# A change to a kernel

A Trainium2 kernel in raw Bass. Each change is traced through the code before it is run; then its result is given, and at the end why.

## The inputs

From the reference program:

~~~python
D_MODEL = 1024
BATCH = 1
SEQ = 512
DEPTH = 2
DEC_BATCH = 8
DEC_SEQ = 8
PAST_LEN = 4096
PAGE_SIZE = 128
N_A_LAYERS = DEPTH // 2
N_B_LAYERS = DEPTH - N_A_LAYERS
D_RNN = D_MODEL
RG_BLOCKS = 8
RG_BLOCK_W = D_RNN // RG_BLOCKS
CONV_W = 4
RG_C = 8.0
HEAD_DIM = 64
N_HEADS = D_MODEL // HEAD_DIM
N_KV_HEADS = 4
GROUP = N_HEADS // N_KV_HEADS
WINDOW = 128
ROPE_THETA = 10000.0
N_KEYS = 128
N_EXPERTS = N_KEYS * N_KEYS
PEER_HEADS = 8
PEER_TOPK = 16
D_KEY = 256
PEER_CHUNK = 128
EPS = 1e-6
kernel_name = 'yoco_rglru_swa_sink_peer_step'
_drawn_inputs = setup_inputs
def setup_inputs(seed: int = 0) -> dict:
    key = jax.random.key(seed)
    ks = jax.random.split(key, 32)
    f32 = jnp.float32
    def nrm(k, shape, scale):
        return jax.random.normal(k, shape, f32) * scale
    def gain(k, shape):
        return 1.0 + 0.02 * jax.random.normal(k, shape, f32)
    na, nb = N_A_LAYERS, N_B_LAYERS
    a0 = jax.random.uniform(ks[10], (na, D_RNN), f32, 0.9, 0.999)
    return {
        'x_prompt': nrm(ks[0], (BATCH, SEQ, D_MODEL), 1.0),
        'x_sample': nrm(ks[1], (DEC_BATCH, DEC_SEQ, D_MODEL), 1.0),
        'state_conv': nrm(ks[2], (na, DEC_BATCH, CONV_W - 1, D_RNN), 1.0),
        'state_h': nrm(ks[3], (na, DEC_BATCH, D_RNN), 0.5),
        'cache_k': nrm(ks[4], (DEC_BATCH, WINDOW, N_KV_HEADS, HEAD_DIM), 1.0),
        'cache_v': nrm(ks[5], (DEC_BATCH, WINDOW, N_KV_HEADS, HEAD_DIM), 1.0),
        'rg_norm': gain(ks[6], (na, D_MODEL)),
        'rg_w_in': nrm(ks[7], (na, D_MODEL, 2 * D_RNN), D_MODEL ** -0.5),
        'rg_conv_w': nrm(ks[8], (na, CONV_W, D_RNN), CONV_W ** -0.5),
        'rg_conv_b': nrm(ks[9], (na, D_RNN), 0.02),
        'rg_wa': nrm(ks[11], (na, RG_BLOCKS, RG_BLOCK_W, RG_BLOCK_W), RG_BLOCK_W ** -0.5),
        'rg_ba': nrm(ks[12], (na, D_RNN), 0.02),
        'rg_wx': nrm(ks[13], (na, RG_BLOCKS, RG_BLOCK_W, RG_BLOCK_W), RG_BLOCK_W ** -0.5),
        'rg_bx': nrm(ks[14], (na, D_RNN), 0.02),
        'rg_lambda': jnp.log(a0) - jnp.log1p(-a0),
        'rg_w_out': nrm(ks[15], (na, D_RNN, D_MODEL), D_RNN ** -0.5),
        'kv_norm': gain(ks[16], (D_MODEL,)),
        'w_kv': nrm(ks[17], (D_MODEL, 2 * N_KV_HEADS * HEAD_DIM), D_MODEL ** -0.5),
        'attn_norm': gain(ks[18], (nb, D_MODEL)),
        'w_q': nrm(ks[19], (nb, D_MODEL, N_HEADS * HEAD_DIM), D_MODEL ** -0.5),
        'sinks': nrm(ks[20], (nb, N_HEADS), 1.0),
        'w_o': nrm(ks[21], (nb, N_HEADS * HEAD_DIM, D_MODEL), (N_HEADS * HEAD_DIM) ** -0.5),
        'ffn_norm': gain(ks[22], (DEPTH, D_MODEL)),
        'peer_wq': nrm(ks[23], (DEPTH, D_MODEL, PEER_HEADS * D_KEY), D_MODEL ** -0.5),
        'peer_subkeys': nrm(ks[24], (DEPTH, 2, N_KEYS, D_KEY // 2), (D_KEY // 2) ** -0.5),
        'peer_u': nrm(ks[25], (DEPTH, N_EXPERTS, D_MODEL), D_MODEL ** -0.5),
        'peer_v': nrm(ks[26], (DEPTH, N_EXPERTS, D_MODEL), 0.1),
        'final_norm': gain(ks[27], (D_MODEL,)),
    }
def setup_inputs(seed=0):
    import zlib
    import numpy as np
    out = dict(_drawn_inputs(seed))
    spreads = {}
    factors = {'rg_ba': 8.0,
     'rg_bx': 7.859,
     'kv_norm': 2.856,
     'attn_norm': 8.0,
     'sinks': 12.006,
     'ffn_norm': 5.47,
     'final_norm': 9.624}
    for name, (base, spread) in spreads.items():
        noise = np.random.default_rng([zlib.crc32(name.encode()), seed]).standard_normal(out[name].shape)
        drawn = base * np.exp(spread * noise) if base else spread * noise
        out[name] = __import__('jax').numpy.asarray(drawn.astype(out[name].dtype))
    for name, factor in factors.items():
        out[name] = (out[name] * factor).astype(out[name].dtype)
    return out
~~~

## The kernel

This version passes the check below. Parts that the changes do not touch are left out, as marked.

~~~python
from contextlib import ExitStack
import concourse.bass as bass
from concourse import mybir
F32 = mybir.dt.float32
F32R = mybir.dt.float32r
U32 = mybir.dt.uint32
ALU = mybir.AluOpType
ACT = mybir.ActivationFunctionType
X = mybir.AxisListType.X
P = 128
D = 1024
NC = D // P
TP, NB, TS = 512, 8, 8
T = TP + NB * TS
H2 = T // 2
TT = -(-T // P)
CW = 4
# ... lines 18 to 20 left out
NQB = TP // WIN
# ... lines 22 to 27 left out
NA = KEYS * DN // TP
SMP = NB * TS
# ... lines 30 to 42 left out
C_N = C_MS + WIN + TS
(N_RG, N_F0, N_KV, N_AT, N_F1, N_FIN) = (NC * i for i in range(6))
P_CW = 6 * NC
P_CB = P_CW + CW * NC
P_BA = P_CB + NC
P_BX = P_BA + NC
P_LAM = P_BX + NC
P_H0 = P_LAM + NC
P_SINK = P_H0 + NC * NB
P_SKS = P_SINK + NH
P_SK = P_SKS + 1
P_N = P_SK + 4 * KEYS
W_IN, W_A, W_X, W_OUT, W_PQ0, W_K, W_Q, W_O, W_PQ1, W_N = 0, 16, 17, 18, 26, 42, 44, 52, 60, 76
D_IN, D_A, D_X, D_OUT, D_PQ0, D_K, D_Q, D_O, D_PQ1, D_N = 0, 16, 24, 32, 40, 56, 58, 66, 74, 90
def tiles_made(w):
    if w < W_A:
        return w + 1
# ... lines 60 to 65 stand in the diff
EXP_S, EXP_T = 12, (22, 34, 54)
TURN_T = (32, 52, 66)
GROUP0, GROUPS_PER_TILE = 53, 1.4
SCR = 4
EARLY, LATE = (0, 1, 3), 2
HOTS = 24
GE = 8
PHID0_AT, PHID1_AT = 64, 4
KEPT = 8
DOTS_UP = 193
def turned_tile(n):
    return (n - KEPT) % KEYS
def groups_of(m):
    lo = min(int(max(0, m - GROUP0) * GROUPS_PER_TILE), DN // 4)
    hi = min(int(max(0, m + 1 - GROUP0) * GROUPS_PER_TILE), DN // 4)
    return range(lo, hi)
def gathers_by(m):
    if m < 7:
        n = 0
    elif m < 9:
        n = 4 * (m - 6)
    elif m < GROUP0:
# ... lines 88 to 102 left out
        self.eng, self.sem, self.n = eng, sem, 0
# ... lines 104 to 108 left out
class Span:
    def __init__(self, nc, at, end):
        self.nc, self.at, self.end = nc, at, end
    def take(self, name, shape, dt=F32):
        size = 4
        for n in shape[1:]:
            size *= n
        t = self.nc.alloc_sbuf_tensor_at(name, shape, dt, offset=self.at, align_bytes=32)
        self.at += -(-size // 32) * 32
        assert self.at <= self.end, (name, self.at, self.end)
        return t
SB_LO, SB_HI = 16512, 229344
def decoder(nc, xin, consts, params, wts, wv, stconv, kcT, kc, vc, uT, u, v,
            yT, convP, hOut, kNew, vNewP, vNewS, kKeep, vKeep, convS, gate_dram, s_dram):
    with ExitStack() as ctx:
        sems = {}
        def sem(name):
            if name not in sems:
                sems[name] = ctx.enter_context(nc.semaphore(name))
            return sems[name]
        ps = ctx.enter_context(nc.psum_tensor("ps", [P, 8, 512], F32))
        base = Span(nc, SB_LO, SB_HI)
        xT = base.take("xT", [P, NC, T])
        cst = base.take("cst", [P, C_COS])
        prm = base.take("prm", [P, P_N])
# ... lines 134 to 139 stand in the diff
        high = base.take("high", [P, 3, NC, P], F32R)
        x_at = base.at
        xh = base.take("xh", [P, NC, T], F32R)
        xl = base.take("xl", [P, NC, T], F32R)
        xn_at = base.at
        xn = base.take("xn", [P, NC, T])
        free_at = base.at
        ident = cst[:, C_ID:C_ID + P]
        iota = cst[:, C_IOTA:C_IOTA + P]
        fold = cst[:, C_FOLD:C_FOLD + SMP]
        st = Span(nc, x_at, xn_at)
        ig = st.take("ig", [P, NC, T])
        dec = st.take("dec", [P, NC, T])
        st = Span(nc, free_at, SB_HI)
        gate = st.take("gate", [P, NC, T])
        xpre = st.take("xpre", [P, NC, TP + CW - 1])
        xpreS = st.take("xpreS", [P, NC, NB, TS + CW - 1])
        xc = st.take("xc", [P, NC, T])
# ... lines 158 to 164 stand in the diff
        vc_sb = st.take("vc_sb", [P, NB, NKV * HD])
        st = Span(nc, free_at, SB_HI)
        atc = st.take("atc", [P, C_N - C_COS])
        qR = st.take("qR", [HD, NH, T])
        kR = st.take("kR", [HD, NKV, T])
        qS = st.take("qS", [HD, NB, NH, TS])
        vtok = st.take("vtok", [P, TT, NKV * HD])
        rot_at = st.at
        rot = st.take("rot", [P, 2, T])
        rc = st.take("rc", [P, 2, T])
        wv_at = st.at
        wv_sb = st.take("wv_sb", [P, NC, NKV * HD])
        st = Span(nc, rot_at, wv_at)
        pss = st.take("pss", [P, NB, WIN + TS])
        pssT = st.take("pssT", [P, NB, P])
        st = Span(nc, wv_at, SB_HI)
        pssN = st.take("pssN", [TS, NB, P])
# ... lines 182 to 184 left out
        st = Span(nc, free_at, SB_HI)
# ... lines 186 to 193 left out
        top_at = st.at
# ... lines 195 to 204 left out
        gblk_at = st.at
        gblk = st.take("gblk", [P, 2, KEYS, GB])
        st = Span(nc, top_at, gblk_at)
        hotA = st.take("hotA", [P, HOTS, KEYS])
        hotB = st.take("hotB", [P, HOTS, KEYS])
        gt = Span(nc, top_at, gblk_at).take("gt", [P, 2, NGB, GE * GB])
        st = Span(nc, gblk_at, SB_HI)
# ... lines 212 to 216 left out
        st = Span(nc, gblk_at, SB_HI)
        hh = st.take("hh", [P, 3, DN], F32R)
        hl = st.take("hl", [P, 3, DN], F32R)
        more_at = st.at
        raw2 = st.take("raw2", [P, 4, NC, P])
        low2 = Span(nc, more_at, SB_HI).take("low2", [P, 4, NC, P], F32R)
        rowsA = Span(nc, xn_at, free_at).take("rowsA", [P, ROWS // 2, D])
        st = Span(nc, x_at, xn_at)
        ytok = st.take("ytok", [P, ND, D])
        accS0 = st.take("accS0", [P, D])
        accS1 = st.take("accS1", [P, D])
        def row_slot(k):
            r = k % ROWS
            return rowsB[:, r] if r < ROWS // 2 else rowsA[:, r - ROWS // 2]
        def tile_raw(m):
            return raw2[:, m % 8] if m >= KEYS and m % 8 < 4 else raw[:, m % 4]
        def tile_low(m):
            return low2[:, m % 8] if m >= KEYS and m % 8 < 4 else low[:, m % 4]
        def halves(lo):
            return ps[:, lo:lo + 2, 0:H2]
        def two(ap):
            return ap.rearrange("p (h t) -> p h t", h=2)
# ... lines 239 to 245 stand in the diff
        s_pairs = s_dram.rearrange("l a p n -> l (a p n)").rearrange("l (g p n) -> l g p n", p=P, n=2 * DN)
        XS0, XS1, YC = 2, 4, (2, 4, 0)
        ACC, SCS, TURN, IOTA = 6, 6, 6, 7
        iotaP = ps[:, IOTA, 0:KEYS]
        keyP = ps[:, IOTA, KEYS:KEYS + 2 * PH * TOPK]
        sbP = ps[:, IOTA, KEYS + 2 * PH * TOPK:]
        block = ctx.enter_context(nc.Block())
        @block.sync
        def _(spq):
            for h in range(2):
                spq.dma_start(xT[:, 4 * h:4 * h + 4], xin[:, 4 * h:4 * h + 4]).then_inc(sem(f"x_loaded{h}"), 16)
# ... lines 257 to 264 stand in the diff
            def experts(l):
                w_end, d_end = (W_K, W_N)[l], (D_K, D_N)[l]
                def load_gates(g):
                    spq.dma_start(gt[:, g % 2], gate_dram[l].rearrange("b p (g n) -> p b g n", n=GE * GB)
                                  [:, :, turned_tile(g * GE) // GE]
                                  ).then_inc(sem(f"gt_loaded{g % 2}"), 16)
                def load_hidden(q):
                    spq.dma_start(sring[:, q % 4].rearrange("p a t -> p (a t)"), s_pairs[l, turned_tile(2 * q) // 2]
                                  ).then_inc(sem(f"s_loaded{q % 4}"), 16)
                def load_v(n):
                    spq.dma_start(tile_raw(KEYS + n), v_tiles[l, turned_tile(n)].rearrange("e (c d) -> e c d", c=NC)
                                  ).then_inc(sem(f"v_loaded{n % 8}"), 16)
                for m in range(KEYS):
                    if m < 2:
                        spq.wait_ge(sem("w_split"), splits_made(w_end - 2 + m))
                    elif m < 4:
                        spq.wait_ge(sem("tile_done"), d_end - 3 + m)
# ... lines 282 to 291 left out
                    spq.wait_ge(sem("mm_done"), after("mm_done", l, KEYS - 3 + q))
                    load_v(q + 4)
                    if q == 0:
                        load_gates(1)
                for n in range(8, KEYS):
                    j = n - 8
                    spq.wait_ge(sem("mm_done"), after("mm_done", l, KEYS + j + 1))
                    load_v(n)
                    if j % 2 == 0:
                        if j < KEPT:
                            spq.wait_ge(sem(f"s_stored{j // 2}"), 16 * (l + 1) * (KEYS - KEPT) // 8)
                        spq.wait_ge(sem("h_split"), after("h_split", l, j + 2))
                        load_hidden(j // 2 + 4)
                    if j % GE == GE - 4 and j // GE + 2 < KEYS // GE:
                        spq.wait_ge(sem("h_mul"), after("h_mul", l, j + 4))
                        load_gates(j // GE + 2)
# ... lines 308 to 321 stand in the diff
            spq.dma_start(wv_sb[:, :, :], wv).then_inc(sem("wv_loaded"), 16)
            load_weights(W_K, W_Q + 2)
            spq.wait_ge(sem("v_ready"), 1)
            spq.dma_start(vNewP, vtok[:, NQB - 1]).then_inc(sem("out_done"), 16)
            spq.dma_start(vNewS, vtok[0:NB * TS, NQB]).then_inc(sem("out_done"), 16)
            spq.wait_ge(sem("k_ready"), 2)
            spq.dma_start(kNew, kR[:, :, TP - WIN:T]).then_inc(sem("out_done"), 16)
            load_weights(W_Q + 2, W_O + 2)
            spq.wait_ge(sem("tile_done"), D_O)
            for b in range(NB):
                spq.dma_start(vnew[:, b], vtok[b * TS:(b + 1) * TS, NQB]).then_inc(sem("vnew_loaded"), 16)
            spq.dma_start(kc_sb[:, :, :, :], kcT).then_inc(sem("kc_loaded"), 16)
            spq.dma_start(vc_sb[:, :, :], vc).then_inc(sem("vc_loaded"), 16)
            load_weights(W_O + 2, W_N)
            experts(1)
            spq.wait_ge(sem("y_ready"), NC)
            spq.dma_start(yT, xn[:, :, :]).then_inc(sem("out_done"), 16)
            spq.wait_ge(sem("states_out"), 48)
            spq.wait_ge(sem("out_done"), 16 * 4)
        @block.gpsimd
        def _(pool):
            pool.memset(ones[:, :], 1.0).then_inc(sem("ones_ready"), 1)
            pool.memset(xpre[:, :, 0:CW - 1], 0.0).then_inc(sem("pad_ready"), 1)
            pool.dma_start(xpreS[:, :, :, 0:CW - 1].rearrange("p c b k -> p (c b) k"), stconv
                           ).then_inc(sem("st_loaded"), 16)
            def split_weights(lo, hi):
# ... lines 348 to 371 stand in the diff
                                       ).then_inc(sem("w_split"), 1)
            def gather(l, k):
                if k == 0:
                    pool.wait_ge(sem("picked"), after("picked", l, 1))
                elif k == S0:
                    pool.wait_ge(sem("picked"), after("picked", l, 2))
                if k == ROWS // 2:
                    pool.wait_ge(sem("xs_done"), after("xs_done", l, 1))
                if k >= ROWS:
                    pool.wait_ge(sem("row_used"), after("row_used", l, k - ROWS + 1))
                c = k % (S0 + S1)
                pool.indirect_dma_start(
                    out=row_slot(k), out_offset=None, in_=u if k < S0 + S1 else v,
                    in_offset=bass.IndirectOffsetOnAxis(ap=pick[:, c:c + 1], axis=0)
                ).then_inc(sem(f"row_loaded{k % ROWS}"), 16)
            def experts(l):
                k = 0
                for m in range(KEYS):
                    pool.wait_ge(sem("hi_ready"), after("hi_ready", l, m + 1))
                    pool.tensor_tensor(low[:, m % 4], raw[:, m % 4], high[:, (m + 2) % 3].bitcast(F32),
                                       ALU.subtract).then_inc(sem("lo_ready"), 1)
# ... lines 393 to 398 left out
            for l, (lo, hi) in enumerate(((0, W_K), (W_K, W_N))):
                split_weights(lo, hi)
                experts(l)
            pool.wait_ge(sem("kept"), 32)
        @block.scalar
        def _(act):
            def square(s):
                if s:
                    act.wait_ge(sem("x_ready"), s)
                    act.wait_ge(sem("tile_done"), (0, D_PQ0, D_K, D_PQ1, D_N)[s])
                for c in range(NC):
                    if not s and c % 4 == 0:
                        act.wait_ge(sem(f"x_loaded{c // 4}"), 16)
                    act.activation(xn[:, c], xT[:, c], ACT.Square).then_inc(sem("sq_ready"), 1)
                if s in (1, 3):
                    high_weight((0, 1)[s // 3], 0)
                    high_weight((0, 1)[s // 3], 1)
                act.wait_ge(sem("ms_ready"), s + 1)
# ... lines 417 to 423 stand in the diff
                for c in range(NC):
                    act.wait_ge(sem("x_whole"), k * NC + c + 1)
                    act.activation(xh[:, c], xn[:, c], ACT.Copy).then_inc(sem("xh_ready"), 1)
            def rg_lru():
                square(0)
                act.activation(sp[:, 0], prm[:, P_LAM:P_LAM + NC], ACT.Exp, scale=-1.0
                               ).then_inc(sem("softplus_step"), 1)
                split_x(X_IN)
                act.wait_ge(sem("softplus_step"), 2)
                act.activation(sp[:, 2], sp[:, 1], ACT.Ln).then_inc(sem("softplus_step"), 1)
                for f in range(NC):
                    act.wait_ge(sem("tile_done"), D_IN + f + 1)
                    act.activation(two(gate[:, f]), halves(dbank(f)), ACT.Gelu_apprx_tanh
                                   ).then_inc(sem("d_free"), 1)
                act.wait_ge(sem("pad_ready"), 1)
                act.wait_ge(sem("st_loaded"), 16)
                for f in range(NC):
                    d = D_IN + NC + f
                    b = dbank(d)
                    act.wait_ge(sem("tile_done"), d + 1)
                    act.activation(xpre[:, f, CW - 1:CW - 1 + H2], ps[:, b, 0:H2], ACT.Copy)
                    act.activation(xpre[:, f, CW - 1 + H2:CW - 1 + TP], ps[:, b + 1, 0:TP - H2], ACT.Copy
                                   ).then_inc(sem("pre_copied"), 1)
                    act.activation(xpreS[:, f, :, CW - 1:],
                                   ps[:, b + 1, TP - H2:H2].rearrange("p (b s) -> p b s", b=NB),
                                   ACT.Copy).then_inc(sem("d_free"), 1)
                for k, (d0, dst, bias) in enumerate(((D_A, rg, P_BA), (D_X, ig, P_BX))):
                    for f in range(NC):
                        act.wait_ge(sem("tile_done"), d0 + f + 1)
                        act.activation(two(dst[:, f]), halves(dbank(d0 + f)), ACT.Sigmoid,
                                       bias=prm[:, bias + f:bias + f + 1]).then_inc(sem("d_free"), 1)
                act.wait_ge(sem("d_free"), D_OUT)
# ... lines 456 to 466 left out
                split_x(X_OUT)
            def queries(l):
                d0 = (D_PQ0, D_PQ1)[l]
# ... lines 470 to 476 left out
                for f in range(2 * PH):
                    act.wait_ge(sem("tile_done"), d0 + f + 1)
# ... lines 479 to 485 left out
                    act.activation(two(qT[:, f % 6]), halves(dbank(d0 + f)), ACT.Copy).then_inc(sem("d_free"), 1)
# ... lines 487 to 490 left out
            def high_tile(l, m):
# ... lines 492 to 497 left out
                elif m:
                    act.wait_ge(sem("tile_done"), (D_K, D_N)[l] - 2 + m)
                act.activation(high[:, (m + 2) % 3], tile_raw(m), ACT.Copy).then_inc(sem("hi_ready"), 1)
# ... lines 501 to 579 left out
            def rope_shift(first_tile, n):
                for f in range(n):
                    d = first_tile + f
                    act.wait_ge(sem("tile_done"), d + 1)
                    if d - D_K >= 2:
                        act.wait_ge(sem("roped"), d - D_K - 1)
                    for q in range(4):
                        src = 32 * (q ^ 1)
                        ins = act.activation(two(rot[32 * q:32 * q + 32, d % 2]),
                                             ps[src:src + 32, dbank(d):dbank(d) + 2, 0:H2], ACT.Copy)
                    ins.then_inc(sem("rot_ready"), 1)
            def attention():
# ... lines 592 to 595 left out
                act.activation(vtok[0:NB * TS, 4], ps[0:NB * TS, 6, 0:NKV * HD], ACT.Copy
                               ).then_inc(sem("v_ready"), 1)
                act.wait_ge(sem("tile_done"), D_Q)
# ... lines 599 to 622 left out
                act.activation(pssN[:, :, :].rearrange("p (b j) k -> p b (j k)", b=2), ps[0:TS, 6:8, :],
# ... lines 624 to 638 left out
        def _(dve):
# ... lines 640 to 647 left out
            def low_half(k, c):
                dve.wait_ge(sem("xh_ready"), k * NC + c + 1)
                dve.tensor_tensor(xl[:, c], xn[:, c], xh[:, c].bitcast(F32), ALU.subtract
                                  ).then_inc(sem("xl_ready"), 1)
# ... lines 652 to 659 left out
            def add_residual(d0):
                for f in range(NC):
                    dve.wait_ge(sem("tile_done"), d0 + f + 1)
                    dve.tensor_tensor(two(xT[:, f]), two(xT[:, f]), halves(dbank(d0 + f)), ALU.add
                                      ).then_inc(sem("d_free"), 1)
            def rg_lru():
# ... lines 666 to 684 left out
                for f in range(NC):
                    dve.wait_ge(sem("pre_copied"), f + 1)
                    dve.wait_ge(sem("d_free"), D_IN + NC + f + 1)
                    outs = (xc[:, f, 0:TP], xc[:, f, TP:T].rearrange("p (b s) -> p b s", b=NB))
                    def tap(k):
                        return (xpre[:, f, k:k + TP], xpreS[:, f, :, k:k + TS])
                    for k in range(CW):
                        w = prm[:, P_CW + k * NC + f:P_CW + k * NC + f + 1]
                        for o, i in zip(outs, tap(k)):
# ... lines 694 to 698 left out
                            if k < CW - 1:
                                chain.did(ins)
                        if k < CW - 1:
                            chain.settle()
                    ins.then_inc(sem("xc_ready"), 1)
                for f in range(NC):
                    dve.wait_ge(sem("d_free"), D_X + f + 1)
# ... lines 706 to 710 left out
                starts = dec[:, :, TP:T].rearrange("p c (b s) -> p c b s", b=NB)[:, :, :, 0]
                bstarts = ig[:, :, TP:T].rearrange("p c (b s) -> p c b s", b=NB)[:, :, :, 0]
# ... lines 713 to 722 left out
                for f in range(NC + lag):
                    if f < NC:
                        dve.wait_ge(sem("mult_ready"), f + 1)
                        chain.did(dve.tensor_tensor(ig[:, f], ig[:, f], rg[:, f], ALU.mult))
                    if f >= lag:
                        low_half(X_OUT, f - lag)
                    if f < NC:
                        chain.settle()
                        chain.did(dve.tensor_tensor(bstarts[:, f], bstarts[:, f], ah0[:, f], ALU.add))
                        chain.settle()
                        dve.tensor_tensor_scan(rg[:, f], dec[:, f], ig[:, f], 0.0, ALU.mult, ALU.add
                                               ).then_inc(sem("scanned"), 1)
                dve.wait_ge(sem("scanned"), NC)
                chain.did(dve.tensor_copy(hlast[:, :, 0:1], rg[:, :, TP - 1:TP]))
                dve.tensor_copy(hlast[:, :, 1:1 + NB],
                                rg[:, :, TP:T].rearrange("p c (b s) -> p c b s", b=NB)[:, :, :, TS - 1]
# ... lines 739 to 745 stand in the diff
                dve.wait_ge(sem("sc_copied"), after("sc_copied", l, j + 1))
                for i, t in enumerate(EARLY):
                    chain.did(dve.max(sv[:, t, j, 0:8], b[:, i]))
                chain.settle()
                for i, t in enumerate(EARLY):
                    chain.did(dve.max_index(si[:, t, j, 0:8], sv[:, t, j, 0:8], b[:, i]))
                    chain.did(dve.match_replace(sc2[:, i], sv[:, t, j, 0:8], b[:, i], BIG))
                chain.settle()
                dve.memset(mark[:, :], 0.0).then_inc(sem("sc_read"), 1)
                for i, t in enumerate(EARLY):
                    chain.did(dve.max(sv[:, t, j, 8:16], sc2[:, i]))
                chain.settle()
                for i, t in enumerate(EARLY):
                    chain.did(dve.max_index(si[:, t, j, 8:16], sv[:, t, j, 8:16], sc2[:, i]))
            def stage1_late(js):
# ... lines 761 to 764 left out
                for i, j in enumerate(js):
# ... lines 766 to 768 left out
                for i, j in enumerate(js):
                    chain.did(dve.max(sv[:, LATE, j, 8:16], sc2[:, i]))
                chain.settle()
                for i, j in enumerate(js):
                    chain.did(dve.max_index(si[:, LATE, j, 8:16], sv[:, LATE, j, 8:16], sc2[:, i]))
                chain.settle()
            def stage1_samples(l, q):
                def scores(a):
                    return ps[:, SCS, a * KEYS:(a + 1) * KEYS]
                best, at = svS[:, 2 * q:2 * q + 2], siS[:, 2 * q:2 * q + 2]
# ... lines 779 to 782 left out
                for a in range(2):
                    chain.did(dve.max_index(at[:, a, 0:8], best[:, a, 0:8], scores(a)))
# ... lines 785 to 790 left out
                for a in range(2):
                    chain.did(dve.max_index(at[:, a, 8:16], best[:, a, 8:16], scS2[:, a]))
                chain.settle()
            def experts(l):
                rows_done = 0
                def dots(n):
                    nonlocal rows_done
                    for k in range(rows_done, min(rows_done + n, GATH)):
# ... lines 799 to 816 left out
                        elif c in (0, S0):
# ... lines 818 to 826 left out
                def best_pairs(svt, sit, nh, g, ex, ia, ib, free=None, between=None):
# ... lines 828 to 833 left out
                    at = 0
                    for i, n, w in PAIR_ROWS:
                        chain.did(dve.tensor_tensor(
                            c[:, :, at:at + n * w].rearrange("p h (i j) -> p h i j", j=w),
                            s4[:, :, 0, i:i + n].unsqueeze(3).broadcast_to([P, nh, n, w]),
                            sb[:, :, 0:w].unsqueeze(2).broadcast_to([P, nh, n, w]), ALU.add))
                        at += n * w
# ... lines 841 to 861 left out
                    dve.tensor_tensor(ex, cv[:, 0:nh], cv[:, 0:nh, 0:1].broadcast_to([P, nh, TOPK]),
                                      ALU.subtract).then_inc(sem("ex_in"), 1)
# ... lines 864 to 891 left out
                    chain.did(dve.tensor_tensor(j_, q_, t_, ALU.subtract))
# ... lines 893 to 934 left out
                def one_hots(t):
                    dve.wait_ge(sem("slot_ready"), after("slot_ready", l, t + 1))
                    for g in range(t * P // 4, (t + 1) * P // 4):
# ... lines 938 to 940 left out
                        for a, hot in enumerate((hotA, hotB)):
# ... lines 942 to 957 left out
                def low_hidden(n):
                    dve.wait_ge(sem("hh_ready"), after("hh_ready", l, n + 1))
                    dve.tensor_tensor(hl[:, n % 3], sring[:, n // 2 % 4, n % 2], hh[:, n % 3].bitcast(F32),
                                      ALU.subtract).then_inc(sem("h_split"), 1)
                if l == 0:
                    dve.wait_ge(sem("consts_loaded"), 16)
                def low_tile(m):
                    dve.wait_ge(sem("hi_ready"), after("hi_ready", l, m + 1))
                    dve.tensor_tensor(tile_low(m), tile_raw(m), high[:, (m + 2) % 3].bitcast(F32), ALU.subtract
# ... lines 967 to 1016 left out
                for k in range(NC):
                    dve.wait_ge(sem("y_turned"), after("y_turned", l, k + 1))
                    dve.tensor_tensor(xT[:, k, 0:TP], xT[:, k, 0:TP], ps[:, (2, 3, 0, 1)[k % 4], :], ALU.add
                                      ).then_inc(sem("y_added"), 1)
                dve.wait_ge(sem("fold_done"), l + 1)
                dve.tensor_tensor(xT[:, :, TP:T], xT[:, :, TP:T], ps[:, ACC, :].rearrange("p (c t) -> p c t", c=NC),
# ... lines 1023 to 1025 left out
            def rope(d0, n, dst):
                for f in range(n):
# ... lines 1028 to 1031 left out
                    dve.tensor_tensor(two(rc[:, r]), halves(dbank(d)), two(atc[:, 0:T]), ALU.mult
                                      ).then_inc(sem("d_free"), 1)
                    chain.settle()
                    dve.wait_ge(sem("d_free"), d + 1)
# ... lines 1036 to 1038 left out
            def attention():
# ... lines 1040 to 1044 left out
                dve.wait_ge(sem("tile_done"), D_Q)
# ... lines 1046 to 1050 left out
                dve.tensor_copy(qS[:, :, :, :], qR[:, :, TP:T].rearrange("p h (b s) -> p b h s", b=NB)
                                ).then_inc(sem("qS_ready"), 1)
                ob = xn
                dve.wait_ge(sem("tile_done"), D_O)
                U = NQB * NKV
                def scale_max(u):
# ... lines 1057 to 1077 left out
                    dve.tensor_tensor(m[:, 3, 0:GRP], sk, m[:, 0, 0:GRP], ALU.subtract
# ... lines 1079 to 1098 left out
                def sample_max():
                    dve.wait_ge(sem("s_scores"), 1)
                    for h in range(2):
                        chain.did(dve.scalar_tensor_tensor(
                            pss[:, 4 * h:4 * h + 4],
                            sbank(h).rearrange("p b (j k) -> p (b j) k", j=2)[:, :, 0:WIN + TS], HD ** -0.5,
                            atc[:, C_MS - C_COS:C_MS - C_COS + WIN + TS].unsqueeze(1).broadcast_to([P, NB // 2, WIN + TS]),
# ... lines 1106 to 1113 left out
                    dve.tensor_tensor(pss[:, :, :], pss[:, :, :],
                                      sm[:, 0, 0].unsqueeze(2).broadcast_to([P, NB, WIN + TS]), ALU.subtract
# ... lines 1116 to 1134 left out
                dve.tensor_tensor(pss[:, :, :], pss[:, :, :],
                                  sm[:, 0, 5].unsqueeze(2).broadcast_to([P, NB, WIN + TS]), ALU.mult
                                  ).then_inc(sem("s_ready"), 1)
                dve.wait_ge(sem("s_out"), 1)
                for g in range(GRP):
                    e = g % 2
                    for bb in range(2):
                        ins = dve.tensor_copy(
                            ob[e * HD:(e + 1) * HD, :, TP:T].rearrange("p (k c) (b s) -> p c b k s", k=NKV, b=NB)
# ... lines 1144 to 1153 left out
                dve.wait_ge(sem("d_free"), D_PQ1)
                dve.memset(mark[:, :], 0.0).then_inc(sem("x_ready"), 1)
            rg_lru()
            for l, (s, off) in enumerate(((1, N_F0), (3, N_F1))):
# ... lines 1158 to 1160 left out
                norm_apply(off, (X_F0, X_F1)[l])
                experts(l)
            norm_stats(4)
            norm_apply(N_FIN, None)
        @block.tensor
        def _(pe):
            def sum_squares(s):
                if s == 0:
                    pe.wait_ge(sem("ones_ready"), 1)
                for c in range(NC):
                    pe.wait_ge(sem("sq_ready"), NC * s + c + 1)
                    for h in range(2):
                        ins = pe.matmul(ps[:, 4 + h, 0:H2], ones[:, :], xn[:, c, h * H2:(h + 1) * H2],
                                        start=(c == 0), stop=(c == NC - 1))
                ins.then_inc(sem("sum_done"), 1)
# ... lines 1176 to 1182 stand in the diff
                        pe.wait_ge(sem("xl_ready"), k * NC + c + 1)
                    for j, (a, x) in enumerate(((high[:, i], xh), (high[:, i], xl), (low[:, 2 + i], xh))):
                        for h in range(2):
                            ins = pe.matmul(ps[:, 2 * i + h, 0:H2], a[:, c], x[:, c, h * H2:(h + 1) * H2],
                                            start=(c == 0 and j == 0), stop=(c == NC - 1 and j == 2))
                ins.then_inc(sem("tile_done"), 1)
# ... lines 1189 to 1194 stand in the diff
                    for f in range(NC):
                        d = d0 + f
                        pe.wait_ge(sem("xc_ready"), f + 1)
                        pe.wait_ge(sem("d_free"), d - 1)
                        for h in range(2):
                            ins = pe.matmul(ps[:, dbank(d) + h, 0:H2], raw[:, w % 2, f],
                                            xc[:, f, h * H2:(h + 1) * H2], start=True, stop=True)
                        ins.then_inc(sem("tile_done"), 1)
            def experts(l):
                w0, d0 = (W_PQ0, W_PQ1)[l], (D_PQ0, D_PQ1)[l]
                def scores(j):
                    pe.wait_ge(sem("d_free"), d0 + j + 1)
                    if j >= 2:
                        pe.wait_ge(sem("sc_copied"), after("sc_copied", l, j - 1))
                    sk = prm[:, P_SK + (2 * l + j % 2) * KEYS:P_SK + (2 * l + j % 2 + 1) * KEYS]
                    for i, t in enumerate((*EARLY, LATE)):
# ... lines 1211 to 1213 left out
                def sample_scores(q):
                    if q:
                        pe.wait_ge(sem("scS_read"), after("scS_read", l, q))
                    for j in range(4 * q, 4 * q + 4):
                        e, a = j // 2 % 2, j % 2
                        sk = prm[:, P_SK + (2 * l + a) * KEYS:P_SK + (2 * l + a + 1) * KEYS]
                        ins = pe.matmul(ps[e * SMP:(e + 1) * SMP, SCS, a * KEYS:(a + 1) * KEYS],
                                        qT[:, j % 6, TP:T], sk, start=True, stop=True)
                    ins.then_inc(sem("ss_done"), 1)
                def up(m):
# ... lines 1224 to 1226 left out
                    a, b = high[:, (m + 2) % 3], low[:, m % 4]
                    for c in range(NC):
                        for k, (w, x) in enumerate(((a, xh), (a, xl), (b, xh))):
# ... lines 1230 to 1232 left out
                def sparse_x():
                    for e in range(2):
                        for c in range(NC):
                            pe.matmul(ps[e * SMP:(e + 1) * SMP, XS0 + c // 4, (c % 4) * P:(c % 4 + 1) * P],
                                      xn[:, c, TP:T], ident, start=True, stop=True)
                    pe.wait_ge(sem("sc_copied"), after("sc_copied", l, 2 * PH))
                    for c in range(NC):
                        ins = pe.matmul(ps[:, XS1 + c // 4, (c % 4) * P:(c % 4 + 1) * P],
                                        xn[:, c, DN:TP], ident, start=True, stop=True)
# ... lines 1242 to 1260 left out
                def down(n):
# ... lines 1262 to 1264 left out
                    vh = high[:, (m + 2) % 3].rearrange("p c d -> p (c d)")
                    vl = tile_low(m).rearrange("p c d -> p (c d)")
                    for c in (0, 2, 1):
                        if n == 0:
                            if c == 0:
                                pe.wait_ge(sem("g_copied"), after("g_copied", l, DN // 4))
                            elif c == 2:
# ... lines 1272 to 1274 left out
                        for i, (h, w) in enumerate(((hh, vh), (hh, vl), (hl, vh))):
# ... lines 1276 to 1297 left out
                for f in range(2 * PH):
                    project_tile(w0, d0, f, (X_F0, X_F1)[l])
# ... lines 1300 to 1317 left out
            def attention():
                project(W_K, D_K, 2, X_KV)
# ... lines 1320 to 1326 left out
                project(W_Q, D_Q, NC, X_AT)
# ... lines 1328 to 1361 left out
                def sample_scores():
# ... lines 1363 to 1367 left out
                    for b in range(NB):
                        for kv in range(NKV):
                            o = sbank(b // 4)[32 * kv:32 * kv + 32, b // 2 % 2, (b % 2) * 256:(b % 2) * 256 + WIN + TS]
                            q = qS[:, b, kv * GRP:(kv + 1) * GRP].rearrange("p g s -> p (g s)")
                            pe.matmul(o[:, 0:WIN], q, kc_sb[:, b, kv], start=True, stop=True)
                            ins = pe.matmul(o[:, WIN:], q, kR[:, kv, TP + b * TS:TP + (b + 1) * TS],
# ... lines 1374 to 1386 left out
                pe.wait_ge(sem("s_ready"), 1)
                pe.wait_ge(sem("o_copied"), NQB * NKV)
                for b in range(NB):
                    pe.transpose(ps[:, 4 + b // 4, (b % 4) * P:(b % 4 + 1) * P], pss[:, b, 0:WIN], ident)
                    ins = pe.transpose(ps[0:TS, 6 + b // 4, (b % 4) * P:(b % 4 + 1) * P], pss[:, b, WIN:], ident)
                ins.then_inc(sem("sturn"), 1)
                pe.wait_ge(sem("pssT_ready"), 1)
                for b in range(NB):
                    for kv in range(NKV):
                        o = ps[0:HD, b // 4, (b % 4) * P + 32 * kv:(b % 4) * P + 32 * kv + 32]
                        pe.matmul(o, vc_sb[:, b, kv * HD:(kv + 1) * HD], pssT[:, b, 32 * kv:32 * kv + 32],
                                  start=True, stop=False)
                        ins = pe.matmul(o, vnew[:, b, kv * HD:(kv + 1) * HD], pssN[:, b, 32 * kv:32 * kv + 32],
                                        start=False, stop=True)
                ins.then_inc(sem("s_out"), 1)
                project(W_O, D_O, NC, X_O)
# ... lines 1403 to 1409 stand in the diff
                    attention()
                sum_squares((1, 3)[l])
                experts(l)
            sum_squares(4)
def _shape_constants():
    import numpy as np
    c = np.zeros((P, C_N), np.float32)
    c[:, C_ID:C_ID + P] = np.eye(P)
    c[:, C_IOTA:C_IOTA + P] = np.arange(P)
    half = HD // 2
    inv = np.float32(10000.0) ** (-np.arange(half, dtype=np.float32) / np.float32(half))
    pos = np.concatenate([np.arange(TP), np.tile(4096 + np.arange(TS), NB)]).astype(np.float32)
    ang = (inv[:, None] * pos[None, :]).astype(np.float32).astype(np.float64)
    cos, sin = np.cos(ang), np.sin(ang)
    c[:, C_COS:C_COS + T] = np.tile(cos, (4, 1))
    c[:, C_SIN:C_SIN + T] = np.concatenate([-sin, sin, -sin, sin])
# ... lines 1426 to 1429 left out
    s = q % TS
    c[:, C_MS:C_MS + WIN] = np.where(k > s, 0, BIG)
    c[:, C_MS + WIN:C_MS + WIN + TS] = np.where(np.arange(TS)[None, :] <= s, 0, BIG)
    c[:, C_FOLD:C_FOLD + SMP] = np.tile(np.eye(SMP), (2, 1))
    return c
def kernel(**inputs):
# ... lines 1436 to 1444 left out
    xin = np.concatenate([a["x_prompt"].reshape(TP, D), a["x_sample"].reshape(NB * TS, D)])
# ... lines 1446 to 1451 left out
    params = np.concatenate([
        chunks(gains), chunks(a["rg_conv_w"].ravel()), chunks(a["rg_conv_b"].ravel()),
        chunks(a["rg_ba"].ravel()), chunks(a["rg_bx"].ravel()), chunks(a["rg_lambda"].ravel()), h0,
        np.broadcast_to(sinks, (P, NH)), np.repeat(sinks, TS).reshape(P, 1), subkeys], axis=1)
    w_kv = a["w_kv"]
    wts = np.concatenate([
# ... lines 1458 to 1460 left out
    arrays = {
        "xin": xin, "consts": _shape_constants(), "params": params, "wts": wts,
        "wv": w_kv[:, NKV * HD:].reshape(NC, P, NKV * HD).transpose(1, 0, 2),
        "stconv": a["state_conv"][0].reshape(NB, CW - 1, NC, P).transpose(3, 2, 0, 1).reshape(P, NC * NB, CW - 1),
# ... lines 1465 to 1472 left out
    outs = {
        "yT": (P, NC, T), "convP": (P, NC, CW - 1), "hOut": (P, NC, 1 + NB), "kNew": (HD, NKV, WIN + NB * TS),
        "vNewP": (P, NKV * HD), "vNewS": (NB * TS, NKV * HD), "kKeep": (NB, WIN - TS, NKV * HD),
        "vKeep": (NB, WIN - TS, NKV * HD), "convS": (P, NC * NB, CW - 1),
# ... lines 1477 to 1483 left out
    args.append(nc.dram_tensor("s_dram", (2, NA, P, TP), f32, kind="Internal").ap())
# ... lines 1485 to 1487 left out
    convP = r["convP"].transpose(2, 1, 0).reshape(1, 1, CW - 1, D)
    convS = r["convS"].reshape(P, NC, NB, CW - 1).transpose(2, 3, 1, 0).reshape(1, NB, CW - 1, D)
    h = r["hOut"].transpose(2, 1, 0).reshape(1 + NB, D)
    kn = r["kNew"].transpose(2, 1, 0)
    ks = np.concatenate([r["kKeep"].reshape(NB, WIN - TS, NKV, HD), kn[WIN:].reshape(NB, TS, NKV, HD)], axis=1)
    vs = np.concatenate([r["vKeep"].reshape(NB, WIN - TS, NKV, HD), r["vNewS"].reshape(NB, TS, NKV, HD)], axis=1)
    return (y[:TP].reshape(1, TP, D), y[TP:].reshape(NB, TS, D), convP, h[:1].reshape(1, 1, D),
            kn[:WIN].reshape(1, WIN, NKV, HD), r["vNewP"].reshape(1, WIN, NKV, HD), convS,
            h[1:].reshape(1, NB, D), ks, vs)
~~~

## The check

Each version is built for the chip and then run in the instruction-level simulator with its race detector on. The run must end, and the outputs must be finite and agree with the reference within bounds. A version can fail by a data race, a semaphore race, a deadlock, NaN or inf, wrong values, a read of memory that it has not written, or a refusal by the build. The simulator fills memory that was never written with NaN and refuses most reads of bytes that still belong to an earlier tile.

## Change 1, to the kernel above

~~~diff
--- before.py
+++ after.py
@@ -60,6 +60,9 @@
     if w in (W_A, W_X):
         return D_A + NC * (w - W_A + 1)
     return w + 1 + 2 * (NC - 1)
+OUTS = 4
+def loads_made(w):
+    return (w if w < W_OUT else w - OUTS) // 2 + 1
 def splits_made(w):
     return w + 1 if w < W_A else w - 1
 (X_IN, X_OUT, X_F0, X_KV, X_AT, X_O, X_F1) = range(7)
@@ -134,6 +137,9 @@
         rinv = base.take("rinv", [P, T])
         ones = base.take("ones", [P, P])
         mark = base.take("mark", [P, 1])
+        keepP = base.take("keepP", [P, NC, CW - 1])
+        keepS = base.take("keepS", [P, NC, NB, CW - 1])
+        hlast = base.take("hlast", [P, NC, 1 + NB])
         raw_at = base.at
         raw = base.take("raw", [P, 4, NC, P])
         low = Span(nc, raw_at, SB_HI).take("low", [P, 4, NC, P], F32R)
@@ -158,7 +164,10 @@
         rg = st.take("rg", [P, NC, T])
         sp = st.take("sp", [P, 4, NC])
         ah0 = st.take("ah0", [P, NC, NB])
-        hlast = st.take("hlast", [P, NC, 1 + NB])
+        out_at = st.at
+        outR = st.take("outR", [P, OUTS, NC, P])
+        outL = Span(nc, out_at, SB_HI).take("outL", [P, OUTS, NC, P], F32R)
+        outH = st.take("outH", [P, 2, NC, P], F32R)
         st = Span(nc, x_at, xn_at)
         vnew = st.take("vnew", [TS, NB, NKV * HD])
         kc_sb = st.take("kc_sb", [HD, NB, NKV, WIN])
@@ -239,7 +248,9 @@
         def sbank(u):
             return ps[:, 4 * (u % 2):4 * (u % 2) + 2, :]
         def dbank(d):
-            return 2 * (d % 2)
+            return 2 * (d - D_OUT) if D_OUT <= d < D_OUT + OUTS else 2 * (d % 2)
+        def out_high(f):
+            return (outH[:, 0], outH[:, 1], high[:, 1], high[:, 2])[f]
         def wide(b):
             return ps[:, b:b + 2, :].rearrange("p b n -> p (b n)")
         v_tiles = v.rearrange("(l a b) d -> l a b d", l=2, b=KEYS)
@@ -257,8 +268,11 @@
             spq.dma_start(prm[:, :], params).then_inc(sem("params_loaded"), 16)
             def load_weights(lo, hi):
                 for w in range(lo, hi):
-                    if w - 2 in (W_A, W_X):
-                        spq.wait_ge(sem("tile_done"), tiles_made(w - 2))
+                    if W_OUT <= w < W_OUT + OUTS:
+                        spq.dma_start(outR[:, w - W_OUT], wts[w]).then_inc(sem("out_loaded"), 16)
+                        continue
+                    if w - 2 - OUTS in (W_A, W_X):
+                        spq.wait_ge(sem("tile_done"), tiles_made(w - 2 - OUTS))
                     elif w >= 2:
                         spq.wait_ge(sem("w_split"), splits_made(w - 2))
                     spq.dma_start(raw[:, w % 2], wts[w]).then_inc(sem(f"w_loaded{w % 2}"), 16)
@@ -308,14 +322,13 @@
             load_weights(0, 3)
             spq.dma_start(cst[:, :], consts[:, 0:C_COS]).then_inc(sem("consts_loaded"), 16)
             load_weights(3, W_PQ0)
-            spq.wait_ge(sem("pre_copied"), NC)
-            spq.wait_ge(sem("d_free"), D_A)
-            spq.dma_start(convP, xpre[:, :, TP:TP + CW - 1]).then_inc(sem("states_out"), 16)
-            spq.dma_start(convS, xpreS[:, :, :, TS:TS + CW - 1].rearrange("p c b k -> p (c b) k")
+            load_weights(W_PQ0, W_K)
+            spq.wait_ge(sem("state_kept"), 1)
+            spq.dma_start(convP, keepP[:, :, :]).then_inc(sem("states_out"), 16)
+            spq.dma_start(convS, keepS[:, :, :, :].rearrange("p c b k -> p (c b) k")
                           ).then_inc(sem("states_out"), 16)
             spq.wait_ge(sem("hlast_ready"), 1)
             spq.dma_start(hOut, hlast[:, :, :]).then_inc(sem("states_out"), 16)
-            load_weights(W_PQ0, W_K)
             experts(0)
             spq.wait_ge(sem("x_ready"), 2)
             spq.dma_start(atc[:, :], consts[:, C_COS:C_N]).then_inc(sem("atc_loaded"), 16)
@@ -348,24 +361,42 @@
                 for w in range(lo, hi):
                     if w in (W_A, W_X):
                         continue
-                    if w == W_OUT:
+                    if w == W_PQ0 + 4:
                         pool.dma_start(kKeep, kc[:, TS:WIN]).then_inc(sem("kept"), 16)
                         pool.dma_start(vKeep, vc.rearrange("p b n -> b p n")[:, TS:WIN]).then_inc(sem("kept"), 16)
-                    if w == W_OUT + 2:
+                    if w == W_OUT:
+                        pool.wait_ge(sem("out_loaded"), 16 * OUTS)
+                        pool.wait_ge(sem("tile_done"), D_A)
+                    if W_OUT <= w < W_OUT + OUTS:
+                        f = w - W_OUT
+                        pool.tensor_copy(out_high(f), outR[:, f]).then_inc(sem("wh_ready"), 1)
+                        pool.wait_ge(sem("wh_ready"), splits_made(w))
+                        pool.tensor_tensor(outL[:, f], outR[:, f], out_high(f).bitcast(F32), ALU.subtract
+                                           ).then_inc(sem("w_split"), 1)
+                        continue
+                    if w == W_OUT + OUTS:
+                        pool.wait_ge(sem("pre_copied"), NC)
+                        pool.wait_ge(sem("d_free"), D_A)
+                        pool.tensor_copy(keepP[:, :, :], xpre[:, :, TP:TP + CW - 1])
+                        pool.tensor_copy(keepS[:, :, :, :], xpreS[:, :, :, TS:TS + CW - 1]
+                                         ).then_inc(sem("state_kept"), 1)
+                    if w == W_OUT + OUTS + 1:
                         for f in range(NC):
                             pool.wait_ge(sem("scanned"), f + 1)
                             pool.tensor_tensor(xn[:, f], rg[:, f], gate[:, f], ALU.mult
                                                ).then_inc(sem("x_whole"), 1)
                     n = splits_made(w) - 1
                     wl = low[:, 2 + w % 2]
-                    pool.wait_ge(sem(f"w_loaded{w % 2}"), 16 * (w // 2 + 1))
+                    pool.wait_ge(sem(f"w_loaded{w % 2}"), 16 * loads_made(w))
                     if W_PQ0 <= w < W_K or w >= W_PQ1:
                         pool.wait_ge(sem("qh_ready"), w + 1 - (W_PQ0 if w < W_K else W_PQ1 - 2 * PH))
                         pool.tensor_tensor(wl, raw[:, w % 2], high[:, w % 2].bitcast(F32), ALU.subtract
                                            ).then_inc(sem("w_split"), 1)
                         continue
-                    if n >= 2:
-                        pool.wait_ge(sem("tile_done"), tiles_made(w - 2 if w - 2 not in (W_A, W_X) else w - 4))
+                    if w == W_OUT + OUTS + 1:
+                        pool.wait_ge(sem("tile_done"), D_OUT + OUTS)
+                    elif n >= 2 and w != W_OUT + OUTS:
+                        pool.wait_ge(sem("tile_done"), tiles_made(w - 2))
                     pool.tensor_copy(high[:, w % 2], raw[:, w % 2]).then_inc(sem("wh_ready"), 1)
                     pool.wait_ge(sem("wh_ready"), n + 1 - (2 * PH if w >= W_K else 0))
                     pool.tensor_tensor(wl, raw[:, w % 2], high[:, w % 2].bitcast(F32), ALU.subtract
@@ -417,7 +448,7 @@
                 act.activation(rinv[:, :], rinv[:, :], ACT.Sqrt).then_inc(sem("rms_ready"), 1)
             def high_weight(l, f):
                 w = (W_PQ0, W_PQ1)[l] + f
-                act.wait_ge(sem(f"w_loaded{w % 2}"), 16 * (w // 2 + 1))
+                act.wait_ge(sem(f"w_loaded{w % 2}"), 16 * loads_made(w))
                 act.wait_ge(sem("tile_done"), tiles_made(w - 2))
                 act.activation(high[:, w % 2], raw[:, w % 2], ACT.Copy).then_inc(sem("qh_ready"), 1)
             def split_x(k):
@@ -739,7 +770,6 @@
                                 ).then_inc(sem("hlast_ready"), 1)
                 add_residual(D_OUT)
                 dve.wait_ge(sem("d_free"), D_PQ0)
-                dve.wait_ge(sem("states_out"), 48)
                 dve.memset(mark[:, :], 0.0).then_inc(sem("x_ready"), 1)
             def stage1(l, j):
                 b = sc[:, j % SCR]
@@ -1176,7 +1206,9 @@
             def project_tile(w0, d0, f, k):
                 i, w, d = f % 2, w0 + f, d0 + f
                 pe.wait_ge(sem("w_split"), splits_made(w))
-                if d >= 2:
+                if D_OUT + OUTS <= d < D_OUT + OUTS + 2:
+                    pe.wait_ge(sem("d_free"), d - OUTS + 1)
+                elif d >= 2:
                     pe.wait_ge(sem("d_free"), d - 1)
                 for c in range(NC):
                     if f == 0:
@@ -1189,6 +1221,22 @@
             def project(w0, d0, n, k):
                 for f in range(n):
                     project_tile(w0, d0, f, k)
+            def outputs():
+                pe.wait_ge(sem("d_free"), D_OUT)
+                pe.wait_ge(sem("w_split"), splits_made(W_OUT + OUTS - 1))
+                for c in range(NC):
+                    pe.wait_ge(sem("xl_ready"), X_OUT * NC + c + 1)
+                    for f in range(OUTS):
+                        a, b = out_high(f), outL[:, f]
+                        for j, (w, x) in enumerate(((a, xh), (a, xl), (b, xh))):
+                            for h in range(2):
+                                ins = pe.matmul(ps[:, dbank(D_OUT + f) + h, 0:H2], w[:, c],
+                                                x[:, c, h * H2:(h + 1) * H2],
+                                                start=(c == 0 and j == 0), stop=(c == NC - 1 and j == 2))
+                        if c == NC - 1:
+                            ins.then_inc(sem("tile_done"), 1)
+                for f in range(OUTS, NC):
+                    project_tile(W_OUT, D_OUT, f, X_OUT)
             def rg_gates():
                 for w, d0 in ((W_A, D_A), (W_X, D_X)):
                     pe.wait_ge(sem(f"w_loaded{w % 2}"), 16 * (w // 2 + 1))
@@ -1403,7 +1451,7 @@
             sum_squares(0)
             project(W_IN, D_IN, 2 * NC, X_IN)
             rg_gates()
-            project(W_OUT, D_OUT, NC, X_OUT)
+            outputs()
             for l in range(2):
                 if l == 1:
                     sum_squares(2)
~~~

### Trace

1. The diff, hunk by hunk.
- Helpers: `OUTS = 4` and `loads_made`, a new count for `w_loaded0/1`.
- Base span: `keepP`, `keepS` and `hlast` are added.
- Recurrent span: `hlast` leaves; `outR`, aliased `outL`, and `outH` are added.
- `dbank` gives tiles 32..35 banks 0, 2, 4, 6; `out_high` names outH[0], outH[1], high[1], high[2].
- Sync loader: weights 18..21 go to `outR` on `out_loaded`; the gate-tile waits move to w=22, 23.
- Sync main: PQ0 loads come before the state stores, which now read `keepP`/`keepS`.
- Pool: output splits, state copies at w=22, the `x_whole` loop at w=23, and new tile waits.
- Act: `high_weight` uses `loads_made`.
- DVE: the `states_out` wait goes.
- PE: `project_tile` gets a new d_free rule, and `outputs()` replaces the projection.

2. Space. The base grows by 96 + 768 + 288 = 1152 bytes. From printed shapes, with the `cst` width taken as three blocks (its line is left out), `free_at` is about 127,040. The recurrent span adds 18432 (gate), 16480, 2816, 18432, 18432, 128, 256, reaching about 202,016. `outR` adds 16384 and `outH` 8192, giving about 226,592 against 229,344. That leaves roughly 2.7 KB. The expert span's total cannot be formed because its lines are left out, so the 1152-byte shift there stays unproved either way.

3. Load counts. Slot 0 receives w=0,2,..,16, which is nine loads, then 22. `loads_made(22)` = 18//2+1 = 10, correct. Slot 1 receives 1..17, nine, then 23: 19//2+1 = 10. For w=26: 11+1 = 12, and the loads 22, 24, 26 follow nine, so 12. For w=42: 20, which is 10 for w=22 plus ten more. `rg_gates` keeps 16*(w//2+1) for 16 and 17, still nine.

4. Overwrites of `raw[:, w % 2]`. Load 22 waits `tile_done` for `tiles_made(16)` = 24, so PE has finished with W_A. Load 23 waits 32. Load 24 waits `w_split` >= splits_made(22) = 21, raised after both Pool reads of slot 0. Each load follows completion of the previous load of its slot, so two DMAs never share a slot semaphore in flight. `out_loaded` has four DMAs in flight, but its only wait is for the full 64, which the Trainium skill's DMA page accepts: only the full count means that all data has landed.

5. Pool at w=18. `wh_ready` is 16 after w=0..15. `pool.wait_ge(sem("wh_ready"), splits_made(w))` asks 17, 18, 19, 20 for the four weights, each met by its own copy. Does the copy to high[1] hit a weight in use? `pool.wait_ge(sem("tile_done"), D_A)` waits for all 16 input tiles, the last readers of high[1]; high[2] has no printed use in this phase. `outL[:, f]` overlays `outR[:, f]` exactly, so the subtraction is in place, element on element, and each Pool core handles its own partitions.

6. Pool at w=22. `pre_copied` >= 8 and `d_free` >= 16 cover every Act write of xpre and xpreS. xpre columns 512..514 lie in Act's second copy, ending at 515; xpreS columns 8..10 lie in 3..10. `keepP` has no increment of its own; `keepS` raises `state_kept`. Can the store see an incomplete `keepP`? Each Q7 core runs its instructions in order and an instruction completes when all eight are done, by the GPSIMD page, so completion of `keepS` implies that of `keepP`. The copy operands are SBUF only and agree in shape.
Then `high[:, 0]` and `low[:, 2]` are overwritten without a new tile wait. Their last reader was w=14, covered by the `D_A` wait in step 5, and the first four tiles of `outputs()` use neither. `wh_ready` n+1 = 21 matches 20+1.

7. Pool at w=23. `x_whole` is issued before the tile wait. Then `tile_done` >= 36 protects high[1], read as `out_high(2)`. At w=24 the wait is `tiles_made(22)` = 37, tile 36 finished, which frees high[0] and low[2]. At w=25, 38. At w=26 Act waits 39 in `high_weight`, and Pool's write of low[2] follows `qh_ready`. At w=42, splits_made is 41 and 41-16 = 25; the copies made are 16+8+1 = 25. Counts close.

8. Is there a cycle? `outputs()` waits for `w_split` 20, then `xl_ready` for X_OUT, which needs `x_whole`, which needs Pool past w=22. Pool there needs load 22, which needs `tile_done` 24 from the gate tiles, before `outputs()` on PE. Load 23 needs 32, also earlier. Loads 18..21 wait for nothing after load 17, which needs `w_split` 16. `scanned` comes from DVE, whose lagged low halves need only earlier `x_whole` values. The wait for 36 stands after the eight `x_whole` increments, so PE can finish its four tiles. No cycle appears; the value of `lag` is left out but unchanged.

9. PSUM. `outputs()` opens eight groups in eight different banks: `dbank(32+f)+h` = 0..7. Each starts at c=0, j=0 once and stops at c=7, j=2, so no start clears another group's bits. `d_free` 32 frees banks 0..3. Banks 4 and 5 held the first squares sum; its result feeds the normalised x that PE has already consumed through `xh_ready`/`xl_ready`. Banks 6 and 7 belong to expert work and attention, which on printed lines follow `add_residual`. `tile_done` rises once per f in order, on its final matmul, and PE matmuls complete in program order.
DVE reads tile 32 in banks 0 and 1 while PE works in 2..7, which do not collide. Tile 36 returns to bank 0 after `d_free` 36-4+1 = 33; tile 37 to bank 2 after 34; tile 38 waits 37; tile 39 waits 38. Each is exactly the release of the last tile in that bank.

10. Operand readiness. `w_split` 20 covers `outL` of all four and, through `wh_ready`, the high parts. `xl_ready` for chunk c follows DVE's wait on `xh_ready` for c, so xh is covered. xh and xl overlay ig and dec, but `x_whole` for c follows `scanned` c+1, and the DVE write of xl follows that same scan. All F32R high and low parts are written under F32R names.

11. The removed DVE wait on `states_out` protected xpre, xpreS and hlast from expert buffers. `hlast`, `keepP` and `keepS` now lie in base, with no overlay, and each is written once. The reads of xpre finish before Pool's later `w_split` 21, which tile 36 needs, and `x_ready` needs `d_free` 40. The same chain puts reuse of outR and outH after tile 35's last read. The stores may run late; the final `states_out` wait for 48 covers all three.

12. Sync now issues PQ0 loads before the state stores. Load 41 needs `w_split` for w=39, and neither DVE nor Pool waits for the stores now, so no cycle results. Moving the kept-cache DMAs to w=30 affects DRAM only; `kept` 32 is awaited at the end. Experts start at `splits_made(40)` = 39 with the total reaching 40 at w=41, as needed.

13. Weighing. No fault is found in the printed lines. The riskiest access is Pool overwriting `high[:, 1]` at w=23 while it serves as `out_high(2)`; `pool.wait_ge(sem("tile_done"), D_OUT + OUTS)` closes it. What remains open is the unseen total of the expert span and any early use of banks 6 and 7 in omitted lines. The forecast is that the version passes.

Verdict before the run: it passes the check (chance of passing: 85 in 100).

### Result

The version passed the check. It also gave the right result on a Trainium2 chip.

## Why change 1 passed

A near version failed with a data race:

~~~text
PsumBankConflict: PSUM bank conflict (core 0): PE WRITE(ps) and the earlier DVE READ(ps) both use PSUM bank 0, partitions 0-31, and nothing orders them: the earlier instruction is DVE instruction #155 and engine PE is only synchronized with DVE instructions through #153.
Prior Instruction I-11262 : DVE TensorTensor wait:S[tile_done]>=37 out=[dt.float32@xT_49_set+2304:[[4608, 128], [1, 576]]] in=[dt.float32@xT_49_set+2304:[[4608, 128], [1, 576]], dt.float32@ps_set:[[4096, 128], [512, 2], [1, 288]]] op=AluOpType.add  update:S[d_free]++1
[cut]
~~~

From that version to this one:

~~~diff
--- before.py
+++ after.py
@@ -1207,5 +1207,5 @@
                 i, w, d = f % 2, w0 + f, d0 + f
                 pe.wait_ge(sem("w_split"), splits_made(w))
-                if D_OUT + OUTS <= d < D_PQ0:
+                if D_OUT + OUTS <= d < D_OUT + OUTS + 2:
                     pe.wait_ge(sem("d_free"), d - OUTS + 1)
                 elif d >= 2:
~~~

The change is most easily broken where four-slot banking hands back to two-slot banking. `dbank` puts tiles 32 to 35 in banks 0, 2, 4 and 6 (each with its neighbour), and tiles 36 and 38 both go back to bank 0.

Tile 36 must wait for tile 32's release, `d_free` 33, and tile 37 for tile 33's, 34. The special arm gives both as `d - OUTS + 1`. Tile 38's predecessor in bank 0 is tile 36, so it needs 37, and tile 39 needs 38. The `elif` arm, `d - 1`, gives those. `D_OUT + OUTS <= d < D_OUT + OUTS + 2` divides the cases correctly.

The near version used `d < D_PQ0`, so tile 38 waited only for 35. Its message names the DVE add with `wait:S[tile_done]>=37` and `xT` offset 2304 = 4 × 576, which is tile 36. PE was ordered only through #153, which fits tile 34's add, two before #155. The PE instruction is not named; it is likely tile 38's matmul.

The deciding rule is that two engines may not use one PSUM bank and quadrant unordered. The PSUM page of the Trainium skill and the message both say it; the wait values come from the code.

The trace in hindsight. The forecast was right. Step 9 decided it: it recounted tile 36 after 33, tile 37 after 34, "tile 38 waits 37; tile 39 waits 38", the exact line that the near version had wrong. Step 13 named the `high[:, 1]` overwrite as riskiest; its wait for `tile_done` 36 does hold, but no run shown tests its removal.

Step 2's expert-span total, step 5's free high[2] and step 9's use of banks 6 and 7 rested on left-out lines. The build and the race-checked run settle all three for this version. The correct result on the chip is separate evidence for that run only.

To carry over. When some output tiles get extra PSUM banks and later tiles return to the old rotation, find for each tile the previous user of its bank and check that its release wait names that one, including the second round after the return.
